# A change to a kernel

A Trainium2 kernel in Tile for eight cores. Each change is traced through the code before it is run; then its result is given, and at the end why.

## The inputs

From the reference program:

~~~python
D_MODEL = 2048
BATCH = 1
SEQ = 512
DEPTH = 1
D_MIX = D_MODEL
CHUNK = 128
SGU_GROUPS = 8
SGU_DIM = (D_MIX // 2) // SGU_GROUPS
SGU_WIDTH = SGU_GROUPS * SGU_DIM
HEAD_DIM = 64
N_Q_HEADS = (D_MIX // 2) // HEAD_DIM
N_KV_HEADS = 2
WINDOW = 128
ATTN_WIDTH = N_Q_HEADS * HEAD_DIM
KV_WIDTH = N_KV_HEADS * HEAD_DIM
IN_WIDTH = 2 * SGU_WIDTH + ATTN_WIDTH + 2 * KV_WIDTH
PEER_HEADS = 8
N_KEYS = 128
N_EXPERTS = N_KEYS * N_KEYS
PEER_TOPK = 16
D_QUERY = 256
EXPERT_BLOCK = 128
EPS = 1e-6
kernel_name = "hybrid_gmlp_swa_sink_peer_block"
_first_inputs = setup_float32
_narrow_inputs = setup_float32
_drawn_inputs = setup_float32
def setup_float32(seed: int = 0) -> dict:
    key = jax.random.key(0)
    ks = jax.random.split(key, 16)
    L = DEPTH
    def nrm(k, shape, scale):
        return jax.random.normal(k, shape, jnp.float32) * scale
    return {
        "x": nrm(ks[0], (BATCH, SEQ, D_MODEL), 1.0),
        "norm1_g": 1.0 + nrm(ks[1], (L, D_MODEL), 0.01),
        "w_in": nrm(ks[2], (L, D_MODEL, IN_WIDTH), D_MODEL ** -0.5),
        "sgu_ln_g": 1.0 + nrm(ks[3], (L, SGU_GROUPS, SGU_DIM), 0.01),
        "sgu_ln_b": nrm(ks[4], (L, SGU_GROUPS, SGU_DIM), 0.01),
        "w_spatial": nrm(ks[5], (L, SGU_GROUPS, CHUNK, CHUNK), CHUNK ** -0.5),
        "b_spatial": 1.0 + nrm(ks[6], (L, SGU_GROUPS, CHUNK), 0.01),
        "attn_sinks": nrm(ks[7], (L, N_Q_HEADS), 0.5),
        "w_out": nrm(ks[8], (L, D_MIX, D_MODEL), D_MIX ** -0.5),
        "norm2_g": 1.0 + nrm(ks[9], (L, D_MODEL), 0.01),
        "w_query": nrm(ks[10], (L, D_MODEL, PEER_HEADS * D_QUERY), D_MODEL ** -0.5),
        "sub_keys": nrm(ks[11], (L, 2, N_KEYS, D_QUERY // 2), (D_QUERY // 2) ** -0.5),
        "expert_down": nrm(ks[12], (L, N_EXPERTS, D_MODEL), D_MODEL ** -0.5),
        "expert_up": nrm(ks[13], (L, N_EXPERTS, D_MODEL), PEER_HEADS ** -0.5),
        "norm_f_g": 1.0 + nrm(ks[14], (D_MODEL,), 0.01),
    }
def setup_float32(seed=0):
    import zlib
    import numpy as np
    out = dict(_first_inputs(seed))
    spreads = {}
    factors = {}
    for name, (base, spread) in spreads.items():
        noise = np.random.default_rng([zlib.crc32(name.encode()), seed]).standard_normal(out[name].shape)
        drawn = base * np.exp(spread * noise) if base else spread * noise
        out[name] = __import__('jax').numpy.asarray(drawn.astype(out[name].dtype))
    for name, factor in factors.items():
        out[name] = (out[name] * factor).astype(out[name].dtype)
    return out
def setup_float32(seed=0):
    out = dict(_narrow_inputs(seed))
    wider = {'norm1_g': 4.32,
     'sgu_ln_g': 7.29,
     'sgu_ln_b': 7.58,
     'b_spatial': 5.83,
     'attn_sinks': 11.51,
     'norm2_g': 3.79,
     'norm_f_g': 6.27}
    for name, times in wider.items():
        mean = out[name].mean()
        out[name] = (mean + times * (out[name] - mean)).astype(out[name].dtype)
    return out
def setup_float32(seed=0):
    import zlib
    import numpy as np
    out = dict(_drawn_inputs(seed))
    spreads = {}
    factors = {}
    for name, (base, spread) in spreads.items():
        noise = np.random.default_rng([zlib.crc32(name.encode()), seed]).standard_normal(out[name].shape)
        drawn = base * np.exp(spread * noise) if base else spread * noise
        out[name] = __import__('jax').numpy.asarray(drawn.astype(out[name].dtype))
    for name, factor in factors.items():
        out[name] = (out[name] * factor).astype(out[name].dtype)
    return out
def setup_inputs():
    return {k: jnp.asarray(v).astype(jnp.bfloat16) for k, v in setup_float32(0).items()}
~~~

## The kernel

This version passes the check below. Parts that the changes do not touch are left out, as marked.

~~~python
from contextlib import ExitStack
import concourse.bass as bass
import concourse.tile as tile
from concourse import mybir
BF = mybir.dt.bfloat16
F32 = mybir.dt.float32
U32 = mybir.dt.uint32
ALU = mybir.AluOpType
ACTF = mybir.ActivationFunctionType
AX = mybir.AxisListType
ALL = ("core_a", "core_b", "hbm")
GROUPS = [list(range(8))]
EPS = 1e-6
NEG = -1e30
MARK = -3e38
ON_PE = (0, 1, 5)
def input_shard_spec():
    return {
        "sgu_ln_g": (None, ALL, None),
        "sgu_ln_b": (None, ALL, None),
        "w_spatial": (None, ALL, None, None),
        "b_spatial": (None, ALL, None),
# ... lines 23 to 29 left out
def kernel(tc, ins, outs):
# ... lines 31 to 39 left out
    es = ExitStack()
    with es:
        order = ExitStack()
        order.enter_context(tc.manual_schedule(engines={mybir.EngineType.PE, mybir.EngineType.DVE,
                                                        mybir.EngineType.Activation}))
        P = es.enter_context(tc.sbuf_pool(name="persist", bufs=1))
        PS = es.enter_context(tc.psum_pool(name="ps", bufs=1))
        def pg(shape=(128, 512), dt=F32, name="pg"):
            return PS.tile(list(shape), dt, name=name, tag="g", bufs=4)
        def pt(shape=(128, 1024), dt=BF, name="pt"):
            return PS.tile(list(shape), dt, name=name, tag="t", bufs=2)
        def pd(shape=(128, 1024), dt=BF, name="pd"):
            return PS.tile(list(shape), dt, name=name, tag="d", bufs=2)
        ident = P.tile([128, 128], BF, name="ident")
        blk1 = P.tile([128, 128], BF, name="blk1")
        half = P.tile([128, 1], F32, name="half")
        dT = [P.tile([128, 16, 128], BF, name=f"dT{i}") for i in range(16)]
        h2T = [P.tile([128, 8, 512], BF, name=f"h2T{d}") for d in range(2)]
        x2 = P.tile([128, 4, 256], BF, name="x2")
        gf = P.tile([128, 256], BF, name="gf")
        skT = P.tile([128, 2, 128], BF, name="skT")
        qTr = P.tile([128, 2, 512], BF, name="qTr")
        rbc2 = P.tile([128, 512], BF, name="rbc2")
        xt = P.tile([128, 4, 256], BF, name="xt")
        xr = P.tile([128, 2, 512], BF, name="xr")
        p1 = ExitStack()
        A = p1.enter_context(tc.sbuf_pool(name="p1", bufs=1))
        gsm = A.tile([16, 128], BF, name="gsm")
        wsp = A.tile([128, 128], BF, name="wsp")
        g2s = A.tile([1, 256], BF, name="g2s")
        bsp = A.tile([1, 128], BF, name="bsp")
        snk = A.tile([128, 2], BF, name="snk")
        lng = A.tile([128, 2, 128], BF, name="lng")
        sk = A.tile([128, 2, 128], BF, name="sk")
        wo = A.tile([128, 16, 256], BF, name="wo")
        xo = A.tile([128, 4, 256], BF, name="xo")
        wq = A.tile([128, 16, 256], BF, name="wq")
        dns = []
        dn_pool = []
        def load_dn():
            i = len(dns)
            if 3 <= i < 6:
                dn = dn_pool[0].tile([128, 2048], BF, name=f"dnx{i}")
            else:
                dn = P.tile([128, 2048], BF, name="dn", tag="dn", bufs=3)
            src = down_d[128 * i:128 * (i + 1), :]
            if i in ON_PE:
                nc.sync.dma_start(out=dn[:], in_=src)
            else:
                for e in range(4):
                    nc.sync.dma_start(out=dn[:, 512 * e:512 * (e + 1)],
                                      in_=src[32 * e:32 * (e + 1)].rearrange("a (g c) -> g a c", g=4))
            dns.append(dn)
        def dp_pe(i, hf):
            tp = pd(name="dp")
            v = dns[i][:].rearrange("e (p k) -> e k p", k=16)
            for k in range(8):
                nc.tensor.transpose(tp[:, 128 * k:128 * (k + 1)], v[:, 8 * hf + k], ident[:])
            return i, hf, tp
        def dp_ev(st, eng="a"):
            i, hf, tp = st
            dst = dT[i][:, 8 * hf:8 * hf + 8, :].rearrange("p k e -> p (k e)")
            if eng == "a":
                nc.scalar.copy(dst, tp[:])
            else:
                nc.vector.tensor_copy(dst, tp[:])
        def dpv(i, hf):
            v = dns[i][:].rearrange("p (e b k) -> p k e b", e=4, k=16)
            nc.vector.transpose(dT[i][:, 8 * hf:8 * hf + 8, :].rearrange("p k (e a) -> p k e a", e=4),
                                v[:, 8 * hf:8 * hf + 8])
        onef = A.tile([128, 128], F32, name="onef")
        oneb = A.tile([128, 128], BF, name="oneb")
        identf = A.tile([128, 128], F32, name="identf")
        mask = A.tile([128, 2, 256], BF, name="mask")
        kz = [A.tile([128, 512], BF, name=f"kz{h}") for h in range(2)]
        io_p = A.tile([128, 128], mybir.dt.int32, name="io_p")
        io_f = A.tile([128, 128], F32, name="io_f")
        g1T = A.tile([128, 16], F32, name="g1T")
        ss = A.tile([128, 4], F32, name="ss")
        rstd = A.tile([128, 4], F32, name="rstd")
        dg = A.tile([128, 4, 128], F32, name="dg")
        rbc1 = A.tile([128, 512], F32, name="rbc1")
        g2T = A.tile([128, 2], F32, name="g2T")
        wspT = A.tile([128, 128], BF, name="wspT")
        snf = A.tile([128, 2], F32, name="snf")
        vk = A.tile([128, 4, 192], BF, name="vk")
        vg = A.tile([128, 4, 128], BF, name="vg")
        qT = A.tile([128, 512], BF, name="qT")
        ut = A.tile([128, 512], BF, name="ut")
        uT = A.tile([128, 512], BF, name="uT")
        mx = A.tile([128, 2, 2, 2], F32, name="mx")
        nmx = A.tile([128, 2, 2, 2], F32, name="nmx")
        esk = A.tile([128, 2, 2, 2], F32, name="esk")
        den = A.tile([128, 2, 2, 2], F32, name="den")
        bst = A.tile([128, 4, 6], F32, name="bst")
        mv = A.tile([128, 4, 2], F32, name="mv")
        rs = A.tile([128, 4], F32, name="rs")
        vr = A.tile([128, 4], F32, name="vr")
        nmr = A.tile([128, 4], F32, name="nmr")
        vn = A.tile([128, 4, 128], BF, name="vn")
        aT = A.tile([128, 512], BF, name="aT")
        p0 = ExitStack()
        A0 = p0.enter_context(tc.sbuf_pool(name="p0", bufs=1))
        xs = [A0.tile([128, 2048], BF, name="xs", tag="xs", bufs=4) for _ in range(4)]
        CH = ((0, 4), (4, 8), (8, 16))
        wi = [A0.tile([128, b - a, 512], BF, name=f"wi{a}") for a, b in CH]
        junk = A0.tile([128, 2048], BF, name="junk")
        xT = A0.tile([128, 16, 512], BF, name="xT")
        w_v = w_in.rearrange("(k p) c -> p k c", p=128)
        nc.scalar.dma_start(out=gsm[:], in_=ins["norm1_g"][0].rearrange("(k p) -> k p", p=128))
        def load_x(T):
            nc.sync.dma_start(out=xs[T][:], in_=x[128 * T:128 * (T + 1), :])
# ... lines 152 to 166 left out
        zero = A.tile([128, 512], BF, name="zero")
# ... lines 168 to 191 left out
        nc.gpsimd.memset(kz[1][:], 0.0)
        nc.gpsimd.iota(io_p[:], pattern=[[1, 128]], base=128, channel_multiplier=-1)
        nc.gpsimd.affine_select(out=wsp[:], in_=wsp[:], compare_op=ALU.is_ge, fill=0.0,
                                base=0, pattern=[[-1, 128]], channel_multiplier=1)
        gfl = ins["norm_f_g"].rearrange("(c n) -> c n", c=8).unsqueeze(1).to_broadcast([8, 16, 256])
        def rsqrt(dst, src, scale):
            nc.gpsimd.tensor_scalar(out=dst, in0=src, scalar1=scale, scalar2=EPS, op0=ALU.mult, op1=ALU.add)
            nc.gpsimd.tensor_tensor(out=dst, in0=dst, in1=half[:, 0:1].to_broadcast([128, dst.shape[-1]]), op=ALU.pow)
        def keep_warm(n, warm=None):
            if warm is None:
                warm = pd((128, 512), F32, name="warm")
            for _ in range(n):
                nc.tensor.matmul(warm[:], zero[:, 0:128], zero[:], start=True, stop=True)
        keep_warm(7)
        smp = pt(name="smp")
        nc.tensor.transpose(smp[:, 0:16], gsm[:], ident[0:16, 0:16])
        nc.vector.tensor_copy(g1T[:], smp[:, 0:16])
        def xpose(T):
            for hf in range(2):
                tp = pt() if hf == 0 else pd()
                for k in range(8):
                    kk = hf * 8 + k
                    nc.tensor.transpose(tp[:, 128 * k:128 * (k + 1)], xs[T][:, 128 * kk:128 * (kk + 1)], ident[:])
                dst = xT[:, hf * 8:hf * 8 + 8, 128 * T:128 * (T + 1)]
                src = tp[:].rearrange("p (k t) -> p k t", k=8)
                nc.vector.tensor_tensor(out=dst, in0=src, op=ALU.mult,
                                        in1=g1T[:, 8 * hf:8 * hf + 8].unsqueeze(2).to_broadcast([128, 8, 128]))
            nc.scalar.activation(out=junk[:], in_=xs[T][:], func=ACTF.Square, accum_out=ss[:, T:T + 1])
# ... lines 220 to 222 left out
        def proj(c, p):
            cs = slice(256 * p, 256 * p + 256)
            for k in range(4):
# ... lines 226 to 229 left out
                for b in range(2):
                    T = 2 * p + b
# ... lines 232 to 262 left out
        def kk_evac(T):
            nc.vector.tensor_scalar(out=vk[:, T, 64:192].rearrange("p (r c) -> p r c", r=2),
                                    in0=zn[T // 2][:, T % 2, 128:192].unsqueeze(1).to_broadcast([128, 2, 64]),
                                    scalar1=rstd[:, T:T + 1], scalar2=None, op0=ALU.mult)
        def vv_evac(T):
            nc.vector.tensor_scalar(out=vk[:, T, 0:64], in0=zn[T // 2][:, T % 2, 192:256], scalar1=rstd[:, T:T + 1],
                                    scalar2=None, op0=ALU.mult)
        def vg_evac(T):
            nc.scalar.activation(out=vg[:, T, :], in_=zn[T // 2][:, T % 2, 0:128], func=ACTF.Gelu, scale=rstd[:, T:T + 1])
        def stats(T):
            nc.vector.bn_stats(out=bst[:, T, :], in_=vg[:, T, :])
            nc.vector.bn_aggr(out=mv[:, T, :], in_=bst[:, T, :])
# ... lines 275 to 311 left out
        aTf = A0.tile([128, 8, 512], BF, name="aTf")
        bTf = A0.tile([128, 8, 512], BF, name="bTf")
        sq8 = A0.tile([8, 512], F32, name="sq8")
# ... lines 315 to 321 left out
        pb = [A0.tile([128, 2, 2, 256], BF, name=f"pb{p}") for p in range(2)]
        scs = []
        for p in range(2):
            for h in range(2):
# ... lines 326 to 328 left out
                for b in range(2):
                    T = 2 * p + b
# ... lines 331 to 347 left out
        bT = A0.tile([128, 512], BF, name="bT")
        def att_den(p):
            nc.vector.tensor_tensor(out=den[:, p], in0=den[:, p], in1=esk[:, p], op=ALU.add)
            nc.vector.reciprocal(den[:, p], den[:, p])
        def scale_probs(p, h, b):
            nc.vector.tensor_scalar(out=pb[p][:, h, b, :], in0=pb[p][:, h, b, :], scalar1=den[:, p, h, b:b + 1],
                                    scalar2=None, op0=ALU.mult)
        def att_norm(p, scale=True):
            tpp = pt((128, 2, 2, 2, 128), name="tpp")
            for h in range(2):
                for b in range(2):
                    if scale:
                        scale_probs(p, h, b)
                    for s in range(2):
                        nc.tensor.transpose(tpp[:, h, b, s, :], pb[p][:, h, b, 128 * s:128 * (s + 1)], ident[:])
            return tpp
        def att_evac(tpp):
            pT = A0.tile([128, 2, 2, 2, 128], BF, name="pT", tag="pT", bufs=2)
            nc.vector.tensor_copy(pT[:, 0], tpp[:, 0])
            nc.scalar.copy(pT[:, 1], tpp[:, 1])
            return pT
        def att_out(p, pT):
            ob = pt((128, 256), F32, name="ob")
            for h in range(2):
                for b in range(2):
                    T = 2 * p + b
                    ss_ = [1] if T == 0 else [0, 1]
                    for s in ss_:
                        nc.tensor.matmul(ob[64 * h:64 * h + 64, 128 * b:128 * (b + 1)], vk[:, T - 1 + s, 0:64],
                                         pT[:, h, b, s, :], start=(s == ss_[0]), stop=(s == 1))
            nc.vector.tensor_copy(bT[:, 256 * p:256 * (p + 1)], ob[:])
# ... lines 379 to 384 left out
        pT0 = A0.tile([128, 2, 2, 2, 128], BF, name="pT", tag="pT", bufs=2)
# ... lines 386 to 401 left out
        cc.wait_inc(cc.sems[1], ib, acquire=[bTf[:]])
        d1 = [dp_pe(1, 0), dp_pe(1, 1)]
        load_dn()
        dp_ev(d1[0])
        dp_ev(d1[1])
        for i in (2, 3, 4):
            dpv(i, 0)
            dpv(i, 1)
        load_dn()
        h2l = A0.tile([128, 2, 512], BF, name="h2l")
        x2q = A0.tile([128, 2, 512], BF, name="x2q")
        ssr = A0.tile([1, 512], F32, name="ssr")
        xps = [pg(name=f"xp{d}") for d in range(2)]
        for d in range(2):
            ds = slice(d, 256, 2)
            for k in range(8):
                nc.tensor.matmul(xps[d][:], wo[:, k, ds], aTf[:, k, :], start=(k == 0), stop=False)
            for T in range(4):
                nc.tensor.matmul(xps[d][:, 128 * T:128 * (T + 1)], xo[:, T, ds], ident[:], start=False, stop=False)
        for d in range(2):
            ds = slice(d, 256, 2)
            for k in range(8):
                nc.tensor.matmul(xps[d][:], wo[:, 8 + k, ds], bTf[:, k, :], start=False, stop=(k == 7))
            nc.vector.tensor_scalar(out=h2l[:, d, :], in0=xps[d][:], scalar1=g2T[:, d:d + 1], scalar2=None, op0=ALU.mult)
            nc.scalar.activation(out=x2q[:, d, :], in_=xps[d][:], func=ACTF.Square)
            ih = cc.remote_dma_broadcast_einops(h2T[d][:].rearrange("p c x -> p (c x)"), h2l[:, d, :],
                                                remote_sem=cc.sems[2 + d], repeat="R (i c) x -> S (R i) (c x)",
                                                sizes=dict(i=16, c=8))
            cc.wait_inc(cc.sems[2 + d], ih, acquire=[h2T[d][:]])
        for d in range(2):
            nc.scalar.copy(xr[:, d, :], xps[d][:])
        ssp = pt((1, 512), F32, name="ssp")
        for d in range(2):
            nc.tensor.matmul(ssp[:], oneb[:, 0:1], x2q[:, d, :], start=(d == 0), stop=(d == 1))
        nc.vector.tensor_copy(ssr[:], ssp[:])
        isq = cc.remote_dma_broadcast_einops(sq8[:], ssr[:], remote_sem=cc.sems[4], repeat="R p x -> S (R p) x")
        cc.wait_inc(cc.sems[4], isq, acquire=[sq8[:]])
        d5 = [dp_pe(5, 0), dp_pe(5, 1)]
        dp_ev(d5[0])
        dp_ev(d5[1])
        for T in range(4):
            xtp = pt((128, 256), name="xtp")
            for d in range(2):
                nc.tensor.transpose(xtp[:, 128 * d:128 * (d + 1)], xr[:, d, 128 * T:128 * (T + 1)], ident[:])
            nc.scalar.copy(xt[:, T, :].rearrange("p (m d) -> p d m", d=2), xtp[:].rearrange("p (d m) -> p d m", d=2))
        for i in (6, 7):
            dpv(i, 0)
            dpv(i, 1)
            load_dn()
        qps = [pg(name=f"qp{s}") for s in range(2)]
        def q_half(d, r0=0, r1=8):
            for r in range(r0, r1):
                for s in range(2):
                    nc.tensor.matmul(qps[s][:], wq[:, 2 * r + d, 128 * s:128 * (s + 1)], h2T[d][:, r, :],
                                     start=(d == 0 and r == 0), stop=(d == 1 and r == 7))
        q_half(0)
        q_half(1, 0, 2)
        r2p = pt((128, 4), F32, name="r2p")
        for T in range(4):
            nc.tensor.matmul(r2p[:, T:T + 1], sq8[:, 128 * T:128 * (T + 1)], onef[0:8, 0:1], start=True, stop=True)
        r2c = A0.tile([128, 4], F32, name="r2c")
        dg2 = A0.tile([128, 4, 128], F32, name="dg2")
        nc.vector.tensor_copy(r2c[:], r2p[:])
        rsqrt(r2c[:], r2c[:], 1.0 / 2048)
        nc.vector.tensor_tensor(out=dg2[:], in0=identf[:].unsqueeze(1).to_broadcast([128, 4, 128]),
                                in1=r2c[:].unsqueeze(2).to_broadcast([128, 4, 128]), op=ALU.mult)
        q_half(1, 2, 8)
        rb2 = pt((128, 512), F32, name="rb2")
        nc.tensor.matmul(rb2[:], onef[:], dg2[:].rearrange("p a b -> p (a b)"), start=True, stop=True)
        nc.scalar.copy(rbc2[:], rb2[:])
        for s in range(2):
            nc.vector.tensor_tensor(out=qTr[:, s, :], in0=qps[s][:], in1=rbc2[:], op=ALU.mult)
        dp0 = pg(name="dpm")
        def down_tile(i, dp):
            for d in range(2):
                for r in range(8):
                    nc.tensor.matmul(dp[:], dT[i][:, 2 * r + d, :], h2T[d][:, r, :],
                                     start=(d == 0 and r == 0), stop=(d == 1 and r == 7))
        down_tile(0, dp0)
        for d in range(2):
            for r in range(8):
                nc.vector.tensor_tensor(out=h2T[d][:, r, :], in0=h2T[d][:, r, :], in1=rbc2[:], op=ALU.mult)
        C1.close()
        order.close()
        es.enter_context(tc.manual_schedule(engines={mybir.EngineType.PE, mybir.EngineType.SP}))
        nc.gpsimd.dma_start(out=gf[:], in_=gfl)
        nc.vector.tensor_scalar(out=io_p[:], in0=io_p[:], scalar1=15, scalar2=None, op0=ALU.bitwise_and)
        nc.vector.tensor_copy(io_f[:], io_p[:])
        nc.vector.tensor_scalar(out=blk1[:], in0=io_f[:], scalar1=0.0, scalar2=None, op0=ALU.is_equal)
        p0.close()
        p1.close()
        B = es.enter_context(tc.sbuf_pool(name="p2", bufs=1))
        gat = B.tile([128, 4, 16, 128], BF, name="gat")
        nc.vector.tensor_tensor(out=dp0[:], in0=dp0[:], in1=rbc2[:], op=ALU.mult)
        nc.scalar.activation(out=gat[:, :, 0, :], in_=dp0[:].rearrange("p (q t) -> p q t", q=4), func=ACTF.Gelu)
        io_j = B.tile([128, 128], F32, name="io_j")
        iota = B.tile([128, 128, 8], BF, name="iota")
        nc.gpsimd.iota(io_j[:], pattern=[[1, 128]], base=0, channel_multiplier=0, allow_small_or_imprecise_dtypes=True)
        nc.gpsimd.tensor_copy(iota[:], io_j[:].unsqueeze(2).to_broadcast([128, 128, 8]))
        io16 = io_j[:, 0:16]
        rcv = [B.tile([16, 8, 48], BF, name=f"rcv{q}") for q in range(4)]
        Gr = [B.tile([128, 8, 16, 16], BF, name=f"Gr{q}") for q in range(4)]
        C2 = ExitStack()
        cc = C2.enter_context(tc.collective(replica_groups=GROUPS, sems=9,
                                            shared_outs=[x2[:]] + [t[:] for t in rcv] + [t[:] for t in Gr]))
        IJWs = []
        def route_p(q):
            rc3 = B.tile([16, 3, 8, 16], BF, name="rc3", tag="rc3", bufs=2)
            nc.vector.tensor_copy(rc3[:], rcv[q][:].rearrange("t r (c k) -> t c r k", c=3))
            ptr = pt((128, 3, 16), name="ptr")
            for c in range(3):
                nc.tensor.transpose(ptr[:, c, :], rc3[:, c].rearrange("t r k -> t (r k)"), ident[0:16, 0:16])
            IJW = B.tile([128, 3, 16], BF, name="IJW", tag="IJW", bufs=4)
            nc.vector.tensor_copy(IJW[:], ptr[:])
            IJWs.append(IJW)
        Gss = {}
        def route_g(q, tb):
            IJW = IJWs[q]
            if tb == 0:
                Gss[q] = B.tile([128, 8, 16, 16], BF, name="Gs", tag="Gs", bufs=2)
            Gs = Gss[q]
            oA = B.tile([128, 128, 8], BF, name="oA", tag="oA", bufs=2)
            oB = B.tile([128, 128, 8], BF, name="oB", tag="oB", bufs=2)
            def bc(c):
                return IJW[:, c, 8 * tb:8 * tb + 8].unsqueeze(1).to_broadcast([128, 128, 8])
            nc.vector.tensor_tensor(out=oB[:], in0=iota[:], in1=bc(1), op=ALU.is_equal)
            nc.vector.tensor_tensor(out=oA[:], in0=iota[:], in1=bc(0), op=ALU.is_equal)
            nc.vector.tensor_tensor(out=oA[:], in0=oA[:], in1=bc(2), op=ALU.mult)
            for t4 in range(2):
                gp = pt((128, 512), F32, name="gp")
                for u in range(4):
                    nc.tensor.matmul(gp[:, 128 * u:128 * (u + 1)], oB[:, :, 4 * t4 + u], oA[:, :, 4 * t4 + u],
                                     start=True, stop=True)
                t0 = 8 * tb + 4 * t4
                nc.scalar.copy(Gs[:, :, :, t0:t0 + 4].rearrange("p s i t -> p t (s i)"),
                               gp[:].rearrange("p (t e) -> p t e", t=4))
            if tb == 0:
                return
            ig = cc.remote_dma_broadcast_einops(Gr[q][:].rearrange("p r i t -> p r (i t)"),
                                                Gs[:].rearrange("p s i t -> p s (i t)"),
                                                remote_sem=cc.sems[4 + q], rearrange="R p S x -> S p R x")
            cc.wait_inc(cc.sems[4 + q], ig, acquire=[Gr[q][:]])
        ix2 = cc.remote_dma_broadcast_einops(x2[:].rearrange("p q n -> p (q n)"), xt[:].rearrange("p q n -> p (q n)"),
                                             remote_sem=cc.sems[8], rearrange="R (S i) x -> S (R i) x", sizes=dict(i=16))
        cc.wait_inc(cc.sems[8], ix2, acquire=[x2[:]])
        ssb = B.tile([128, 4, 256], F32, name="ssb")
        for q in range(4):
            rsp = pt((128, 256), F32, name="rsp")
            for s in range(2):
                nc.tensor.matmul(rsp[:, 128 * s:128 * (s + 1)], qTr[:, s, 128 * q:128 * (q + 1)], skT[:, s, :],
                                 start=True, stop=True)
            nc.scalar.copy(ssb[:, q, :], rsp[:])
        def expand(i):
            while len(dns) <= i:
                load_dn()
            dpv(i, 0)
            dpv(i, 1)
        for q in range(4):
            if q in (2, 3):
                expand(6 + q)
            v = B.tile([128, 2, 16], F32, name="v", tag="v", bufs=2)
            ix = B.tile([128, 2, 16], U32, name="ix", tag="ix", bufs=2)
            ixf = B.tile([128, 2, 16], F32, name="ixf", tag="ixf", bufs=2)
            for s in range(2):
                sv = ssb[:, q, 128 * s:128 * (s + 1)]
                wk = B.tile([128, 128], F32, name="wk", tag="wk", bufs=2)
                nc.vector.max(out=v[:, s, 0:8], in_=sv)
                nc.vector.max_index(out=ix[:, s, 0:8], in_max=v[:, s, 0:8], in_values=sv)
                nc.vector.match_replace(out=wk[:], in_to_replace=v[:, s, 0:8], in_values=sv, imm_value=MARK)
                nc.vector.max(out=v[:, s, 8:16], in_=wk[:])
                nc.vector.max_index(out=ix[:, s, 8:16], in_max=v[:, s, 8:16], in_values=wk[:])
            nc.vector.tensor_copy(ixf[:], ix[:])
            cd = B.tile([128, 16, 16], F32, name="cd", tag="cd", bufs=2)
            cw = B.tile([128, 256], F32, name="cw", tag="cw", bufs=1)
            nc.vector.tensor_tensor(out=cd[:], in0=v[:, 0, :].unsqueeze(2).to_broadcast([128, 16, 16]),
                                    in1=v[:, 1, :].unsqueeze(1).to_broadcast([128, 16, 16]), op=ALU.add)
            cdf = cd[:].rearrange("p a b -> p (a b)")
            tv = B.tile([128, 16], F32, name="tv", tag="tv", bufs=2)
            ti = B.tile([128, 16], U32, name="ti", tag="ti", bufs=2)
            nc.vector.max(out=tv[:, 0:8], in_=cdf)
            nc.vector.max_index(out=ti[:, 0:8], in_max=tv[:, 0:8], in_values=cdf)
            nc.vector.match_replace(out=cw[:], in_to_replace=tv[:, 0:8], in_values=cdf, imm_value=MARK)
            nc.vector.max(out=tv[:, 8:16], in_=cw[:])
            nc.vector.max_index(out=ti[:, 8:16], in_max=tv[:, 8:16], in_values=cw[:])
            ab = B.tile([128, 2, 16], U32, name="ab", tag="ab", bufs=2)
            abf = B.tile([128, 2, 16], F32, name="abf", tag="abf", bufs=2)
            nc.vector.tensor_scalar(out=ab[:, 0, :], in0=ti[:], scalar1=4, scalar2=None, op0=ALU.logical_shift_right)
            nc.vector.tensor_scalar(out=ab[:, 1, :], in0=ti[:], scalar1=15, scalar2=None, op0=ALU.bitwise_and)
            nc.vector.tensor_copy(abf[:], ab[:])
            pk = B.tile([128, 3, 16], BF, name="pk", tag="pk", bufs=2)
            ef = B.tile([128, 2, 16], F32, name="ef", tag="ef", bufs=2)
            for s in range(2):
                oh = B.tile([128, 16, 16], F32, name="oh", tag="oh", bufs=1)
                nc.vector.tensor_tensor(out=oh[:], in0=abf[:, s, :].unsqueeze(2).to_broadcast([128, 16, 16]),
                                        in1=io16.unsqueeze(1).to_broadcast([128, 16, 16]), op=ALU.is_equal)
                nc.vector.tensor_tensor(out=oh[:], in0=oh[:], in1=ixf[:, s, :].unsqueeze(1).to_broadcast([128, 16, 16]),
                                        op=ALU.mult)
                nc.vector.tensor_reduce(out=ef[:, s, :], in_=oh[:], axis=AX.X, op=ALU.add)
            nc.vector.tensor_copy(pk[:, 0:2, :], ef[:])
            nm = B.tile([128, 1], F32, name="nm", tag="nm", bufs=2)
            zs = B.tile([128, 1], F32, name="zs", tag="zs", bufs=2)
            nc.vector.tensor_scalar(out=nm[:], in0=tv[:, 0:1], scalar1=-1.0, scalar2=None, op0=ALU.mult)
            nc.scalar.activation(out=tv[:], in_=tv[:], func=ACTF.Exp, bias=nm[:], accum_out=zs[:])
            nc.vector.reciprocal(zs[:], zs[:])
            nc.vector.tensor_scalar(out=pk[:, 2, :], in0=tv[:], scalar1=zs[:], scalar2=None, op0=ALU.mult)
            iq = cc.remote_dma_broadcast_einops(rcv[q][:], pk[:].rearrange("p a b -> p (a b)"), remote_sem=cc.sems[q],
                                                rearrange="R (S i) x -> S i R x", sizes=dict(i=16))
            cc.wait_inc(cc.sems[q], iq, acquire=[rcv[q][:]])
        up = [B.tile([128, 2048], BF, name=f"up{i}") for i in range(8)]
        up = [u[:] for u in up] + [dT[i][:].rearrange("p k e -> p (k e)") for i in range(8)]
        def load_up(i):
            nc.sync.dma_start(out=up[i], in_=up_d[128 * i:128 * (i + 1), :])
        for i in range(16):
            if i in (5, 6, 8, 9):
                route_p((5, 6, 8, 9).index(i))
            if 7 <= i < 15:
                route_g((i - 7) // 2, (i - 7) % 2)
            if i > 0:
                dp = pg(name="dpm")
                down_tile(i, dp)
                nc.scalar.activation(out=gat[:, :, i, :], in_=dp[:].rearrange("p (q t) -> p q t", q=4), func=ACTF.Gelu)
            if 4 <= i < 10:
                expand(i + 6)
            if i >= 4:
                load_up(i - 4)
            if i >= 12:
                load_up(i)
        C2.close()
        for q in range(4):
            for i0, i1 in ((0, 8), (8, 12), (12, 15), (15, 16)) if q == 0 else ((0, 16),):
                gv = gat[:, q, i0:i1].rearrange("p i (r t) -> p i r t", r=8)
                nc.vector.tensor_tensor(out=gv, in0=gv, in1=Gr[q][:, :, i0:i1].rearrange("p r i t -> p i r t"), op=ALU.mult)
        y2 = B.tile([128, 4, 256], BF, name="y2")
        epst = B.tile([128, 1], F32, name="epst")
        nc.gpsimd.memset(epst[:], EPS)
        def gemm_up(q, banks, ns, i0, i1):
            for i in range(i0, i1):
                for n in ns:
                    nc.tensor.matmul(banks[n][:], gat[:, q, i, :], up[i][:, 512 * n:512 * (n + 1)],
                                     start=(i == 0), stop=(i == 15))
        def reduce_out(q, banks, ns):
            ys = dT[8 + q][:].rearrange("p k e -> p (k e)")
            for n in ns:
                if n % 2 == 0:
                    nc.vector.tensor_copy(ys[:, 512 * n:512 * (n + 1)], banks[n][:])
                else:
                    nc.scalar.copy(ys[:, 512 * n:512 * (n + 1)], banks[n][:])
            c0, c1 = 512 * ns[0], 512 * (ns[-1] + 1)
            pr = slice(c0 // 16, c1 // 16)
            nch = (c1 - c0) // 256
            with tc.collective(replica_groups=GROUPS, shared_outs=[y2[:]], shared_ins=[ys[:, c0:c1]], sems=1) as cc:
                inc = cc.remote_dma_broadcast_einops(y2[pr, q, :], ys[:, c0:c1], remote_sem=cc.sems[0],
                                                     reduce="R (S i) (c n) -> S (c i) n", op=ALU.add,
                                                     sizes=dict(i=16, c=nch))
                cc.wait_inc(cc.sems[0], inc, acquire=[y2[pr, q, :]], acquire_for_writing=[ys[:, c0:c1]])
        def finish_tile(q, sb):
            fg = dT[12 + q][:].rearrange("p k e -> p (k e)")
            x3 = B.tile([128, 256], F32, name="x3", tag="x3", bufs=2)
            s3 = B.tile([128, 1], F32, name="s3", tag="s3", bufs=2)
            s3b = B.tile([128, 1], BF, name="s3b", tag="s3b", bufs=2)
            jk3 = B.tile([128, 256], BF, name="jk3", tag="jk3", bufs=2)
            fo = B.tile([128, 256], BF, name="fo", tag="fo", bufs=2)
# ... lines 664 to 667 left out
            nc.tensor.matmul(sb, blk1[:], s3b[:], start=True, stop=True)
            nc.scalar.activation(out=s3[:], in_=sb, func=ACTF.Sqrt, scale=1.0 / 2048, bias=epst[:])
            nc.vector.reciprocal(s3[:], s3[:])
            nc.vector.scalar_tensor_tensor(out=fo[:], in0=x3[:], scalar=s3[:], in1=gf[:], op0=ALU.mult, op1=ALU.mult)
            with tc.collective(replica_groups=GROUPS, shared_outs=[fg], sems=1) as cc:
                inc = cc.remote_dma_broadcast_einops(fg, fo[:], remote_sem=cc.sems[0],
# ... lines 674 to 676 left out
        def banks_for(q):
            return [pg(name="yb") if q % 2 == 0 else (pt if n % 2 == 0 else pd)((128, 512), F32, name="yb2")
                    for n in range(4)]
        bk = banks_for(0)
        gemm_up(0, bk, range(4), 0, 16)
        reduce_out(0, bk, range(4))
        for q in (1, 2):
            prev, bk = bk, banks_for(q)
            gemm_up(q, bk, range(4), 0, 10)
            finish_tile(q - 1, prev[0][:, 0:1])
            gemm_up(q, bk, range(4), 10, 16)
            reduce_out(q, bk, range(4))
        prev, bk = bk, banks_for(3)
        gemm_up(3, bk, range(2), 0, 16)
        reduce_out(3, bk, range(2))
        gemm_up(3, bk, range(2, 4), 0, 3)
        finish_tile(2, prev[0][:, 0:1])
        gemm_up(3, bk, range(2, 4), 3, 16)
# ... lines 695 to 697 left out
~~~

## The check

Each version is built for the chip and then run in the instruction-level simulator with its race detector on. The run must end, and the outputs must be finite and agree with the reference within bounds. A version can fail by a data race, a semaphore race, a deadlock, NaN or inf, wrong values, a read of memory that it has not written, or a refusal by the build. The simulator fills memory that was never written with NaN and refuses most reads of bytes that still belong to an earlier tile. Tile gives a tile its slot at its first write; tiles of one tag take their slots in the order in which the code first writes them, while other ready work may be reordered; a deadlock over slots is found when the kernel is built.

## Change 1, to the kernel above

~~~diff
--- before.py
+++ after.py
@@ -114,7 +114,7 @@
         kz = [A.tile([128, 512], BF, name=f"kz{h}") for h in range(2)]
         io_p = A.tile([128, 128], mybir.dt.int32, name="io_p")
         io_f = A.tile([128, 128], F32, name="io_f")
-        g1T = A.tile([128, 16], F32, name="g1T")
+        g1T = A.tile([128, 16], BF, name="g1T")
         ss = A.tile([128, 4], F32, name="ss")
         rstd = A.tile([128, 4], F32, name="rstd")
         dg = A.tile([128, 4, 128], F32, name="dg")
@@ -202,6 +202,9 @@
                 warm = pd((128, 512), F32, name="warm")
             for _ in range(n):
                 nc.tensor.matmul(warm[:], zero[:, 0:128], zero[:], start=True, stop=True)
+        nc.vector.tensor_scalar(out=io_p[:], in0=io_p[:], scalar1=15, scalar2=None, op0=ALU.bitwise_and)
+        nc.vector.tensor_copy(io_f[:], io_p[:])
+        nc.vector.tensor_scalar(out=blk1[:], in0=io_f[:], scalar1=0.0, scalar2=None, op0=ALU.is_equal)
         keep_warm(7)
         smp = pt(name="smp")
         nc.tensor.transpose(smp[:, 0:16], gsm[:], ident[0:16, 0:16])
@@ -408,6 +411,7 @@
             dpv(i, 0)
             dpv(i, 1)
         load_dn()
+        load_dn()
         h2l = A0.tile([128, 2, 512], BF, name="h2l")
         x2q = A0.tile([128, 2, 512], BF, name="x2q")
         ssr = A0.tile([1, 512], F32, name="ssr")
@@ -423,6 +427,7 @@
             for k in range(8):
                 nc.tensor.matmul(xps[d][:], wo[:, 8 + k, ds], bTf[:, k, :], start=False, stop=(k == 7))
             nc.vector.tensor_scalar(out=h2l[:, d, :], in0=xps[d][:], scalar1=g2T[:, d:d + 1], scalar2=None, op0=ALU.mult)
+            dpv(6, d)
             nc.scalar.activation(out=x2q[:, d, :], in_=xps[d][:], func=ACTF.Square)
             ih = cc.remote_dma_broadcast_einops(h2T[d][:].rearrange("p c x -> p (c x)"), h2l[:, d, :],
                                                 remote_sem=cc.sems[2 + d], repeat="R (i c) x -> S (R i) (c x)",
@@ -430,13 +435,14 @@
             cc.wait_inc(cc.sems[2 + d], ih, acquire=[h2T[d][:]])
         for d in range(2):
             nc.scalar.copy(xr[:, d, :], xps[d][:])
+        load_dn()
+        d5 = [dp_pe(5, 0), dp_pe(5, 1)]
         ssp = pt((1, 512), F32, name="ssp")
         for d in range(2):
             nc.tensor.matmul(ssp[:], oneb[:, 0:1], x2q[:, d, :], start=(d == 0), stop=(d == 1))
         nc.vector.tensor_copy(ssr[:], ssp[:])
         isq = cc.remote_dma_broadcast_einops(sq8[:], ssr[:], remote_sem=cc.sems[4], repeat="R p x -> S (R p) x")
         cc.wait_inc(cc.sems[4], isq, acquire=[sq8[:]])
-        d5 = [dp_pe(5, 0), dp_pe(5, 1)]
         dp_ev(d5[0])
         dp_ev(d5[1])
         for T in range(4):
@@ -444,7 +450,7 @@
             for d in range(2):
                 nc.tensor.transpose(xtp[:, 128 * d:128 * (d + 1)], xr[:, d, 128 * T:128 * (T + 1)], ident[:])
             nc.scalar.copy(xt[:, T, :].rearrange("p (m d) -> p d m", d=2), xtp[:].rearrange("p (d m) -> p d m", d=2))
-        for i in (6, 7):
+        for i in (7, 8):
             dpv(i, 0)
             dpv(i, 1)
             load_dn()
@@ -472,8 +478,10 @@
         for s in range(2):
             nc.vector.tensor_tensor(out=qTr[:, s, :], in0=qps[s][:], in1=rbc2[:], op=ALU.mult)
         dp0 = pg(name="dpm")
-        def down_tile(i, dp):
+        def down_tile(i, dp, mid=None):
             for d in range(2):
+                if d == 1 and mid is not None:
+                    mid()
                 for r in range(8):
                     nc.tensor.matmul(dp[:], dT[i][:, 2 * r + d, :], h2T[d][:, r, :],
                                      start=(d == 0 and r == 0), stop=(d == 1 and r == 7))
@@ -483,11 +491,8 @@
                 nc.vector.tensor_tensor(out=h2T[d][:, r, :], in0=h2T[d][:, r, :], in1=rbc2[:], op=ALU.mult)
         C1.close()
         order.close()
-        es.enter_context(tc.manual_schedule(engines={mybir.EngineType.PE, mybir.EngineType.SP}))
+        es.enter_context(tc.manual_schedule(engines={mybir.EngineType.PE, mybir.EngineType.DVE, mybir.EngineType.SP}))
         nc.gpsimd.dma_start(out=gf[:], in_=gfl)
-        nc.vector.tensor_scalar(out=io_p[:], in0=io_p[:], scalar1=15, scalar2=None, op0=ALU.bitwise_and)
-        nc.vector.tensor_copy(io_f[:], io_p[:])
-        nc.vector.tensor_scalar(out=blk1[:], in0=io_f[:], scalar1=0.0, scalar2=None, op0=ALU.is_equal)
         p0.close()
         p1.close()
         B = es.enter_context(tc.sbuf_pool(name="p2", bufs=1))
@@ -504,29 +509,32 @@
         C2 = ExitStack()
         cc = C2.enter_context(tc.collective(replica_groups=GROUPS, sems=9,
                                             shared_outs=[x2[:]] + [t[:] for t in rcv] + [t[:] for t in Gr]))
-        IJWs = []
-        def route_p(q):
-            rc3 = B.tile([16, 3, 8, 16], BF, name="rc3", tag="rc3", bufs=2)
+        rc3s, IJWs, ohs, Gss = {}, {}, {}, {}
+        def route_c(q):
+            rc3 = rc3s[q] = B.tile([16, 3, 8, 16], BF, name="rc3", tag="rc3", bufs=2)
             nc.vector.tensor_copy(rc3[:], rcv[q][:].rearrange("t r (c k) -> t c r k", c=3))
-            ptr = pt((128, 3, 16), name="ptr")
-            for c in range(3):
-                nc.tensor.transpose(ptr[:, c, :], rc3[:, c].rearrange("t r k -> t (r k)"), ident[0:16, 0:16])
-            IJW = B.tile([128, 3, 16], BF, name="IJW", tag="IJW", bufs=4)
-            nc.vector.tensor_copy(IJW[:], ptr[:])
-            IJWs.append(IJW)
-        Gss = {}
+        def route_p(*qs):
+            for q in qs:
+                ptr = pt((128, 3, 16), name="ptr")
+                for c in range(3):
+                    nc.tensor.transpose(ptr[:, c, :], rc3s[q][:, c].rearrange("t r k -> t (r k)"), ident[0:16, 0:16])
+                IJW = IJWs[q] = B.tile([128, 3, 16], BF, name="IJW", tag="IJW", bufs=4)
+                nc.scalar.copy(IJW[:], ptr[:])
+        def route_o(q, tb):
+            IJW = IJWs[q]
+            oA = B.tile([128, 128, 8], BF, name="oA", tag="oA", bufs=2)
+            oB = B.tile([128, 128, 8], BF, name="oB", tag="oB", bufs=2)
+            ohs[q, tb] = oA, oB
+            def bc(c):
+                return IJW[:, c, 8 * tb:8 * tb + 8].unsqueeze(1).to_broadcast([128, 128, 8])
+            nc.vector.tensor_tensor(out=oA[:], in0=iota[:], in1=bc(0), op=ALU.is_equal)
+            nc.vector.tensor_tensor(out=oB[:], in0=iota[:], in1=bc(1), op=ALU.is_equal)
+            nc.vector.tensor_tensor(out=oA[:], in0=oA[:], in1=bc(2), op=ALU.mult)
         def route_g(q, tb):
-            IJW = IJWs[q]
             if tb == 0:
                 Gss[q] = B.tile([128, 8, 16, 16], BF, name="Gs", tag="Gs", bufs=2)
             Gs = Gss[q]
-            oA = B.tile([128, 128, 8], BF, name="oA", tag="oA", bufs=2)
-            oB = B.tile([128, 128, 8], BF, name="oB", tag="oB", bufs=2)
-            def bc(c):
-                return IJW[:, c, 8 * tb:8 * tb + 8].unsqueeze(1).to_broadcast([128, 128, 8])
-            nc.vector.tensor_tensor(out=oB[:], in0=iota[:], in1=bc(1), op=ALU.is_equal)
-            nc.vector.tensor_tensor(out=oA[:], in0=iota[:], in1=bc(0), op=ALU.is_equal)
-            nc.vector.tensor_tensor(out=oA[:], in0=oA[:], in1=bc(2), op=ALU.mult)
+            oA, oB = ohs[q, tb]
             for t4 in range(2):
                 gp = pt((128, 512), F32, name="gp")
                 for u in range(4):
@@ -551,14 +559,7 @@
                 nc.tensor.matmul(rsp[:, 128 * s:128 * (s + 1)], qTr[:, s, 128 * q:128 * (q + 1)], skT[:, s, :],
                                  start=True, stop=True)
             nc.scalar.copy(ssb[:, q, :], rsp[:])
-        def expand(i):
-            while len(dns) <= i:
-                load_dn()
-            dpv(i, 0)
-            dpv(i, 1)
-        for q in range(4):
-            if q in (2, 3):
-                expand(6 + q)
+        def topk(q):
             v = B.tile([128, 2, 16], F32, name="v", tag="v", bufs=2)
             ix = B.tile([128, 2, 16], U32, name="ix", tag="ix", bufs=2)
             ixf = B.tile([128, 2, 16], F32, name="ixf", tag="ixf", bufs=2)
@@ -566,11 +567,17 @@
                 sv = ssb[:, q, 128 * s:128 * (s + 1)]
                 wk = B.tile([128, 128], F32, name="wk", tag="wk", bufs=2)
                 nc.vector.max(out=v[:, s, 0:8], in_=sv)
+                yield
                 nc.vector.max_index(out=ix[:, s, 0:8], in_max=v[:, s, 0:8], in_values=sv)
+                yield
                 nc.vector.match_replace(out=wk[:], in_to_replace=v[:, s, 0:8], in_values=sv, imm_value=MARK)
+                yield
                 nc.vector.max(out=v[:, s, 8:16], in_=wk[:])
+                yield
                 nc.vector.max_index(out=ix[:, s, 8:16], in_max=v[:, s, 8:16], in_values=wk[:])
+                yield
             nc.vector.tensor_copy(ixf[:], ix[:])
+            yield
             cd = B.tile([128, 16, 16], F32, name="cd", tag="cd", bufs=2)
             cw = B.tile([128, 256], F32, name="cw", tag="cw", bufs=1)
             nc.vector.tensor_tensor(out=cd[:], in0=v[:, 0, :].unsqueeze(2).to_broadcast([128, 16, 16]),
@@ -579,15 +586,23 @@
             tv = B.tile([128, 16], F32, name="tv", tag="tv", bufs=2)
             ti = B.tile([128, 16], U32, name="ti", tag="ti", bufs=2)
             nc.vector.max(out=tv[:, 0:8], in_=cdf)
+            yield
             nc.vector.max_index(out=ti[:, 0:8], in_max=tv[:, 0:8], in_values=cdf)
+            yield
             nc.vector.match_replace(out=cw[:], in_to_replace=tv[:, 0:8], in_values=cdf, imm_value=MARK)
+            yield
             nc.vector.max(out=tv[:, 8:16], in_=cw[:])
+            yield
             nc.vector.max_index(out=ti[:, 8:16], in_max=tv[:, 8:16], in_values=cw[:])
+            yield
             ab = B.tile([128, 2, 16], U32, name="ab", tag="ab", bufs=2)
             abf = B.tile([128, 2, 16], F32, name="abf", tag="abf", bufs=2)
             nc.vector.tensor_scalar(out=ab[:, 0, :], in0=ti[:], scalar1=4, scalar2=None, op0=ALU.logical_shift_right)
+            yield
             nc.vector.tensor_scalar(out=ab[:, 1, :], in0=ti[:], scalar1=15, scalar2=None, op0=ALU.bitwise_and)
+            yield
             nc.vector.tensor_copy(abf[:], ab[:])
+            yield
             pk = B.tile([128, 3, 16], BF, name="pk", tag="pk", bufs=2)
             ef = B.tile([128, 2, 16], F32, name="ef", tag="ef", bufs=2)
             for s in range(2):
@@ -596,41 +611,67 @@
                                         in1=io16.unsqueeze(1).to_broadcast([128, 16, 16]), op=ALU.is_equal)
                 nc.vector.tensor_tensor(out=oh[:], in0=oh[:], in1=ixf[:, s, :].unsqueeze(1).to_broadcast([128, 16, 16]),
                                         op=ALU.mult)
+                yield
                 nc.vector.tensor_reduce(out=ef[:, s, :], in_=oh[:], axis=AX.X, op=ALU.add)
+                yield
             nc.vector.tensor_copy(pk[:, 0:2, :], ef[:])
+            yield
             nm = B.tile([128, 1], F32, name="nm", tag="nm", bufs=2)
             zs = B.tile([128, 1], F32, name="zs", tag="zs", bufs=2)
             nc.vector.tensor_scalar(out=nm[:], in0=tv[:, 0:1], scalar1=-1.0, scalar2=None, op0=ALU.mult)
+            yield
             nc.scalar.activation(out=tv[:], in_=tv[:], func=ACTF.Exp, bias=nm[:], accum_out=zs[:])
             nc.vector.reciprocal(zs[:], zs[:])
+            yield
             nc.vector.tensor_scalar(out=pk[:, 2, :], in0=tv[:], scalar1=zs[:], scalar2=None, op0=ALU.mult)
+            yield
             iq = cc.remote_dma_broadcast_einops(rcv[q][:], pk[:].rearrange("p a b -> p (a b)"), remote_sem=cc.sems[q],
                                                 rearrange="R (S i) x -> S i R x", sizes=dict(i=16))
             cc.wait_inc(cc.sems[q], iq, acquire=[rcv[q][:]])
+        def zipped(*gens):
+            gens = list(gens)
+            while gens:
+                gens = [g for g in gens if next(g, 1) is None]
+        def expand(i):
+            while len(dns) < min(16, i + 3):
+                load_dn()
+            dpv(i, 0)
+            dpv(i, 1)
         up = [B.tile([128, 2048], BF, name=f"up{i}") for i in range(8)]
         up = [u[:] for u in up] + [dT[i][:].rearrange("p k e -> p (k e)") for i in range(8)]
         def load_up(i):
             nc.sync.dma_start(out=up[i], in_=up_d[128 * i:128 * (i + 1), :])
-        for i in range(16):
-            if i in (5, 6, 8, 9):
-                route_p((5, 6, 8, 9).index(i))
-            if 7 <= i < 15:
-                route_g((i - 7) // 2, (i - 7) % 2)
-            if i > 0:
-                dp = pg(name="dpm")
-                down_tile(i, dp)
-                nc.scalar.activation(out=gat[:, :, i, :], in_=dp[:].rearrange("p (q t) -> p q t", q=4), func=ACTF.Gelu)
-            if 4 <= i < 10:
-                expand(i + 6)
-            if i >= 4:
-                load_up(i - 4)
-            if i >= 12:
-                load_up(i)
-        C2.close()
-        for q in range(4):
-            for i0, i1 in ((0, 8), (8, 12), (12, 15), (15, 16)) if q == 0 else ((0, 16),):
-                gv = gat[:, q, i0:i1].rearrange("p i (r t) -> p i r t", r=8)
-                nc.vector.tensor_tensor(out=gv, in0=gv, in1=Gr[q][:, :, i0:i1].rearrange("p r i t -> p i r t"), op=ALU.mult)
+        def gate(q, i0, i1):
+            gv = gat[:, q, i0:i1].rearrange("p i (r t) -> p i r t", r=8)
+            nc.vector.tensor_tensor(out=gv, in0=gv, in1=Gr[q][:, :, i0:i1].rearrange("p r i t -> p i r t"), op=ALU.mult)
+        zipped(topk(0), topk(1))
+        expand(9)
+        zipped(topk(2), topk(3))
+        route_c(0)
+        route_c(1)
+        for i in range(1, 16):
+            dp = pg(name="dpm")
+            if i == 7:
+                expand(10)
+            if i == 10:
+                route_c(2)
+                route_c(3)
+            if 8 <= i < 13:
+                expand(i + 3)
+            if i >= 9:
+                route_o((i - 9) // 2, (i - 9) % 2)
+            if i >= 10:
+                route_g((i - 10) // 2, (i - 10) % 2)
+            down_tile(i, dp, (lambda: route_p(0, 1)) if i == 8 else (lambda: route_p(2, 3)) if i == 11 else None)
+            nc.scalar.activation(out=gat[:, :, i, :], in_=dp[:].rearrange("p (q t) -> p q t", q=4), func=ACTF.Gelu)
+            if i >= 8:
+                load_up(2 * (i - 8))
+                load_up(2 * (i - 8) + 1)
+            if i == 14:
+                gate(0, 0, 8)
+                gate(0, 8, 12)
+        gate(0, 12, 15)
+        gate(0, 15, 16)
         y2 = B.tile([128, 4, 256], BF, name="y2")
         epst = B.tile([128, 1], F32, name="epst")
         nc.gpsimd.memset(epst[:], EPS)
@@ -678,7 +719,15 @@
             return [pg(name="yb") if q % 2 == 0 else (pt if n % 2 == 0 else pd)((128, 512), F32, name="yb2")
                     for n in range(4)]
         bk = banks_for(0)
-        gemm_up(0, bk, range(4), 0, 16)
+        gemm_up(0, bk, range(4), 0, 1)
+        route_o(3, 1)
+        route_g(3, 0)
+        gemm_up(0, bk, range(4), 1, 3)
+        route_g(3, 1)
+        C2.close()
+        for q in range(1, 4):
+            gate(q, 0, 16)
+        gemm_up(0, bk, range(4), 3, 16)
         reduce_out(0, bk, range(4))
         for q in (1, 2):
             prev, bk = bk, banks_for(q)
~~~

### Trace

1. Hunks in the diff's order.
 - `g1T` goes from F32 to BF, [128, 16] in pool p1.
 - The `io_p`/`io_f`/`blk1` computation on VectorE moves up, before `keep_warm(7)`.
 - An extra `load_dn()` is added after the `dpv` of tiles 2, 3, 4 (tag `dn`, 3 slots). `dpv(6, d)` moves inside the d loop. Another `load_dn()` follows the `xr` copies, and `d5` moves before `ssp` (PSUM tag `d`).
 - The late expansion loop becomes `(7, 8)`. `down_tile` gains `mid`.
 - The second `manual_schedule` gains `mybir.EngineType.DVE`.
 - Routing splits into `route_c`, `route_p`, `route_o` and `route_g` (tags `rc3`, `IJW`, `oA`, `oB`, `Gs`).
 - The top-k loop body becomes a generator `topk(q)` with `yield`s, run in pairs by `zipped`. It uses tags `v`, `ix`, `ixf`, `wk`, `cd`, `cw`, `tv`, `ti`, `ab`, `abf`, `pk`, `ef`, `oh`, `nm`, `zs`.
 - `expand` preloads up to i + 3. The tile loop is re-indexed, `gate` is split out, and `C2.close()` moves into the first up GEMM.

2. `g1T` in BF. Its printed writer is `nc.vector.tensor_copy(g1T[:], smp[:, 0:16])`, from a bf16 transpose of bf16 `gsm`, so nothing is rounded. Its printed reader is a broadcast `in1` in SBUF, where VectorE computes in fp32. Closed on the printed lines.

3. `blk1` early. Does `io_p` exist by then? `nc.gpsimd.iota(io_p[:], ... base=128, channel_multiplier=-1)` is printed above the new lines, and Tile orders the cross-engine read. Values 128 + j − p masked with 15 give 0 exactly where j ≡ p mod 16, as before. Left-out lines could read the unmasked `io_p` afterwards; that cannot be judged here. `blk1` is in `persist`, so closing p1 does not lose it.

4. `dn` slots. The number of loads in left-out lines is not visible. `dp_pe(5)` and the old `dpv(6)` and `dpv(7)` fit six loaded before this stretch. Tiles 0, 1, 2 then take the three tagged slots, and 3 to 5 go to `dn_pool`.
 The visible loads would be 6, 7, 8 (slots of 0, 1, 2). Next is 9, after `dpv(6, 0)` and `dpv(6, 1)`, in 6's slot. Then 10 comes after `dpv(7)` and 11 after `dpv(8)`, making 12 loaded.
 `expand(9)` asks for min(16, 12), so it loads none. `expand(10)` loads 12 into 9's slot, after `dpv(9)`. `expand(13)`, `expand(14)` and the last trip `expand(15)` are checked next: the loop has `8 <= i < 13`, so `expand(11)` to `expand(15)`, and 15 is the last tile. Every load follows its slot's reader in the text. If seven were loaded, a load would wait for a later `dpv`, but SP is not in the first phase's manual order.

5. `d5` before `ssp`. Two `pd` tiles take the two `d` banks. The earlier tenants `d1` were read out by `dp_ev(d1[0])` and `dp_ev(d1[1])`, and `ssp` uses tag `t`. PE issues the transposes, then the `ssp` matmuls wait on `x2q`; ScalarE's order has both `x2q` writes earlier. No cycle here.

6. Lockstep of `zipped(topk(0), topk(1))`. `gens = [g for g in gens if next(g, 1) is None]` advances q=0 by one segment, then q=1 by one, and drops a finished generator (which returns 1). Both generators have the same `yield`s, so segments alternate 0, 1, 0, 1.
 First trips: `max` q0, `max` q1, `max_index` q0, `max_index` q1, `match_replace` into `wk` q0, then `wk` q1. `wk` has `bufs=2`, so both live. For s=1, q0's `wk` reuses its own s=0 slot, after q0's `max_index` on it. That tag holds.

7. Do all tags crossed by a `yield` have two slots? `v`, `ix`, `ixf`, `cd`, `tv`, `ti`, `ab`, `abf`, `pk`, `ef`, `nm` and `zs` have `bufs=2`, and each generator takes one tile of each. For the pair (2, 3) the earlier pair has finished all VectorE uses. Two tags differ:
 `cw = B.tile([128, 256], F32, name="cw", tag="cw", bufs=1)`
 `oh = B.tile([128, 16, 16], F32, name="oh", tag="oh", bufs=1)`
 Neither line is altered.

8. `cw` by hand. After `max_index` on `tv[:, 0:8]`, the VectorE text order is:
 (a) q0 `match_replace(out=cw[:], ...)`, the first write of q0's `cw`, taking the only slot; `yield`.
 (b) q1 `match_replace(out=cw[:], ...)`, the first write of q1's `cw`, needing that slot.
 (c) q0 `nc.vector.max(out=tv[:, 8:16], in_=cw[:])`.
 (d) q1 `max`.
 (e) q0 `max_index(... in_values=cw[:])`, the last read of q0's `cw`.
 The slot is free only after (e), so (b) waits for (e).

9. May VectorE run (c) and (e) before (b)? Before the change the second schedule was `engines={PE, SP}`, and the loop finished one q before the next. Now it is `engines={mybir.EngineType.PE, mybir.EngineType.DVE, mybir.EngineType.SP}`, so VectorE keeps the written order and (e) stands behind (b). The Trainium skill gives VectorE a strict FIFO queue, so nothing overtakes on the engine either. Then (b) waits for (e) and (e) for (b): a cycle within one engine. No other engine reads `cw`, and no data arrival can release it.

10. `oh` repeats the pattern. q0 runs `is_equal` and `mult` into `oh`, then yields. q1's `is_equal` wants the single slot while q0's `tensor_reduce(out=ef[:, s, :], in_=oh[:])` is still behind it. It would block too, but `cw` comes first.

11. Remaining routing. `route_o` at i = 9..15 makes (0,0) to (3,0), and `route_o(3, 1)` comes later. `route_g` at i = 10..15 uses (0,0) to (2,1), and (3,0) and (3,1) follow in the up GEMM. At most two `oA`/`oB` pairs are live, matching `bufs=2`.
 `route_p(0, 1)` at i = 8 and `route_p(2, 3)` at i = 11 precede `route_o(0, 0)` and `route_o(2, 0)` (i = 9, 13). `ptr` is a `t` bank, apart from `dp` in `g`, so the split accumulation of `down_tile` keeps its bits. The new `nc.scalar.copy(IJW[:], ptr[:])` reads PSUM, which ScalarE may do.

12. `load_up`. At i = 12 it loads 8 and 9 into `dT[0]` and `dT[1]`; at i = 15 it loads 14 and 15 into `dT[6]` and `dT[7]`, all past their `down_tile`. `gate(0, 0, 8)` at i = 14 follows `route_g(0, 1)` at i = 11 and its `wait_inc`. `gate(0, 15, 16)` follows the last gelu, before any `gemm_up`. No fault in these lines.

13. Weighing. Steps 2 to 5, 11 and 12 show no fault in the printed lines. Steps 8 and 9 give a cycle that depends on no timing: a one-slot tag is claimed by a second tile before the first tile's readers, on an engine held to written order. Slot deadlocks are found at build, before any value or race can appear. The forecast is a deadlock over `cw`, with `oh` as a second instance behind it.

Verdict before the run: it deadlocks (chance of passing: 4 in 100).

### Result

The version deadlocked.

~~~text
concourse.bass_interp.DeadlockException: Deadlock detected!
Tile dn_848 (needed by I-849, InstDMACopy from kernel.py::90) is waiting for a slot of tag 'dn' (without tag= or offset=, a tile's tag is its name) of pool 'persist' (bufs=3); all of that tag's slots are held by dn_730, dn_792, dn_841.
Tile cw_1028 (needed by I-1036, InstMatchReplace from kernel.py::592) is waiting for a slot of tag 'cw' (without tag= or offset=, a tile's tag is its name) of pool 'p2' (bufs=1); all of that tag's slots are held by cw_1022.
If the tiles on a line above must be live at the same time, raise bufs= for their tag or give some of them another tag.
Core 0, ins I-1037, InstMax from kernel.py::594 deadlocked waiting for instruction I-1036, InstMatchReplace from kernel.py::592 to start in instruction I-1037
Core 0, ins I-1038, InstMax from kernel.py::594 deadlocked waiting for instruction I-1036, InstMatchReplace from kernel.py::592 to complete in instruction I-1038
Core 0, ins I-1038, InstMax from kernel.py::594 deadlocked waiting for instruction I-1037, InstMax from kernel.py::594 to start in instruction I-1038
Core 0, ins I-1039, InstMaxIndex from kernel.py::596 deadlocked waiting for instruction I-1037, InstMax from kernel.py::594 to complete in instruction I-1039
Core 0, ins I-1039, InstMaxIndex from kernel.py::596 deadlocked waiting for instruction I-1038, InstMax from kernel.py::594 to start in instruction I-1039
Core 0, ins I-1040, InstMaxIndex from kernel.py::596 deadlocked waiting for instruction I-1036, InstMatchReplace from kernel.py::592 to complete in instruction I-1040
Core 0, ins I-1040, InstMaxIndex from kernel.py::596 deadlocked waiting for instruction I-1039, InstMaxIndex from kernel.py::596 to start in instruction I-1040
Core 0, ins I-1043, InstTensorScalarPtr from kernel.py::600 deadlocked waiting for instruction I-1039, InstMaxIndex from kernel.py::596 to complete in instruction I-1043
[cut]
~~~

## Trying a fix

Steps 7 to 10 found this fault. The line for `cw_1028`, wanted by I-1036 while `cw_1022` holds tag `cw` (bufs=1), is (b) of step 8; I-1037 to I-1040 are (c) to (e). A repair supplies two slots, `oh` included. `dn_848` likely waits for `expand(9)` behind them.

~~~diff
--- before.py
+++ after.py
@@ -580,5 +580,5 @@
             yield
             cd = B.tile([128, 16, 16], F32, name="cd", tag="cd", bufs=2)
-            cw = B.tile([128, 256], F32, name="cw", tag="cw", bufs=1)
+            cw = B.tile([128, 256], F32, name="cw", tag="cwoh", bufs=2)
             nc.vector.tensor_tensor(out=cd[:], in0=v[:, 0, :].unsqueeze(2).to_broadcast([128, 16, 16]),
                                     in1=v[:, 1, :].unsqueeze(1).to_broadcast([128, 16, 16]), op=ALU.add)
@@ -607,5 +607,5 @@
             ef = B.tile([128, 2, 16], F32, name="ef", tag="ef", bufs=2)
             for s in range(2):
-                oh = B.tile([128, 16, 16], F32, name="oh", tag="oh", bufs=1)
+                oh = B.tile([128, 16, 16], F32, name="oh", tag="cwoh", bufs=2)
                 nc.vector.tensor_tensor(out=oh[:], in0=abf[:, s, :].unsqueeze(2).to_broadcast([128, 16, 16]),
                                         in1=io16.unsqueeze(1).to_broadcast([128, 16, 16]), op=ALU.is_equal)
~~~

Both `cw` tiles get a slot; each is last read before the first `oh` write, and each `oh` is reduced before the next. Two shared slots of 1024 bytes replace two single ones, so the space total stays; the printed tiles fill about 207 of 208 KiB, and separate doubling would add 2 KiB. `dn_848` should clear once `dpv(9, 0)` and `dpv(9, 1)` run. The risk is a later fault in routing or in left-out lines; passing is the likelier end. Chance of passing: 80 in 100.

The patched version passed the check.

The patch cures the fault; the pass, which was not on a chip, bears out the two shared slots and that `dn_848` clears with no change to the loads. Neither hunk was tested alone. "I-1037 to I-1040 are (c) to (e)" is false: (e) is I-1039, and I-1040 is q1's `max_index`. "Each `oh` is reduced before the next" is false across the pair: q1's `oh` is written before q0's is reduced. The interleaving stays whole.

## Why change 1 failed

The rule comes from the message and the code: a one-slot tag goes to its next tile only after the last reader of the current one, so that reader must not stand behind the new tile's first write on an engine kept in written order. Before the change the code wrote out each q's whole chain before the next, and VectorE was not in the second `manual_schedule`.

On a chip. The build stops while the instructions are being ordered, so no program exists and nothing reaches a chip.

The trace in hindsight. The trace's forecast was right. Steps 8 and 9 decided it.

Step 4, "The visible loads would be 6, 7, 8", rested on left-out loads and is likely false. dn_841 to dn_848 spans one load's four DMAs and two `dpv` transposes, so dn_848 is the load after `dpv(8)`. It still finds dn_730, dn_792 and dn_841 held, which fits tiles 9, 10 and 11 with dn_848 as tile 12. Seven were then loaded before this stretch, making 13 rather than "making 12 loaded", and "`expand(10)` loads 12" becomes none.

On that count "Every load follows its slot's reader in the text" is false too: the loads of tiles 9 to 12 stand ahead of the `dpv` of tiles 6 to 9, whose slots they take. The step had named that case, a load waiting for a later `dpv`. The patched version leaves these loads alone and passes, so the wait was no fault of its own.

Step 10's `oh` block was never reached, and the patched version gives `oh` two slots as well. Its pass settles the doubts of steps 2 to 5, 11 and 12 for the check.

To carry over. When sequential per-tile chains are interleaved on an engine put under a manual schedule, list every pool tag used in the chain and check that each has a slot for every chain live between a tile's first write and its last read.
